# A change to a kernel

A Trainium2 kernel in Tile. Each change is traced through the code before it is run; then its result is given, and at the end why.

## The inputs

From the reference program:

~~~python
D_MODEL = 1024
BATCH = 1
SEQ = 2048
DEPTH = 1
DEC_BATCH = 1
DEC_SEQ = 64
PAST_LEN = 1024
CHUNK = 64
D_POOL = D_MODEL // 2
N_POOL_GROUPS = 4
POOL_GROUP = D_POOL // N_POOL_GROUPS
POOL_WINDOWS = (2, 4, 8, 16)
POOL_BUF = max(POOL_WINDOWS) - 1
D_LSTM = D_MODEL - D_POOL
N_HEADS = 4
HEAD_DIM = D_LSTM // N_HEADS
D_MIX = D_POOL + D_LSTM
D_IN = D_POOL + 4 * D_LSTM + 2 * N_HEADS
D_FF = 2816
CONV_W = 3
CONV_BUF = CONV_W - 1
EPS = 1e-6
kernel_name = 'hymba_pool_mlstm_convffn_stream'
_drawn_inputs = setup_inputs
def setup_inputs(seed: int = 0) -> dict:
    key = jax.random.key(seed)
    ks = jax.random.split(key, 32)
    f32 = jnp.float32
    nrm = lambda k, s, sc: jax.random.normal(k, s, f32) * sc
    b_i = nrm(ks[0], (DEPTH, N_HEADS), 0.1)
    b_f = jnp.linspace(3.0, 6.0, N_HEADS, dtype=f32)[None, :] + nrm(ks[1], (DEPTH, N_HEADS), 0.1)
    return {
        'x_prompt': nrm(ks[2], (BATCH, SEQ, D_MODEL), 1.0),
        'x_sample': nrm(ks[3], (DEC_BATCH, DEC_SEQ, D_MODEL), 1.0),
        'state_pool': nrm(ks[4], (DEPTH, DEC_BATCH, POOL_BUF, D_POOL), 1.0),
        'state_mlstm_C': nrm(ks[5], (DEPTH, DEC_BATCH, N_HEADS, HEAD_DIM, HEAD_DIM), 0.1),
        'state_mlstm_n': nrm(ks[6], (DEPTH, DEC_BATCH, N_HEADS, HEAD_DIM), 0.1),
        'state_mlstm_m': jax.random.uniform(ks[7], (DEPTH, DEC_BATCH, N_HEADS), f32, 0.0, 1.0),
        'state_conv': nrm(ks[8], (DEPTH, DEC_BATCH, CONV_BUF, 2 * D_FF), 1.0),
        'c_prompt': nrm(ks[9], (BATCH, D_MODEL), 1.0),
        'c_sample': nrm(ks[10], (DEC_BATCH, D_MODEL), 1.0),
        'w_ada': nrm(ks[11], (DEPTH, D_MODEL, 6 * D_MODEL), 0.5 * D_MODEL ** -0.5),
        'b_ada': nrm(ks[12], (DEPTH, 6 * D_MODEL), 0.01),
        'g_norm1': 1.0 + nrm(ks[13], (DEPTH, D_MODEL), 0.05),
        'w_in': nrm(ks[14], (DEPTH, D_MODEL, D_IN), D_MODEL ** -0.5),
        'b_gate': jnp.concatenate([b_i, b_f], -1),
        'w_pool': nrm(ks[15], (DEPTH, N_POOL_GROUPS, POOL_GROUP, POOL_GROUP), POOL_GROUP ** -0.5),
        's_pool': 1.0 + nrm(ks[16], (DEPTH, D_POOL), 0.05),
        'g_head': 1.0 + nrm(ks[17], (DEPTH, D_LSTM), 0.05),
        'w_out': nrm(ks[18], (DEPTH, D_MIX, D_MODEL), D_MIX ** -0.5),
        'g_norm2': 1.0 + nrm(ks[19], (DEPTH, D_MODEL), 0.05),
        'w_up': nrm(ks[20], (DEPTH, D_MODEL, 2 * D_FF), D_MODEL ** -0.5),
        'w_conv': nrm(ks[21], (DEPTH, CONV_W, 2 * D_FF), CONV_W ** -0.5),
        'b_conv': nrm(ks[22], (DEPTH, 2 * D_FF), 0.01),
        'w_down': nrm(ks[23], (DEPTH, D_FF, D_MODEL), D_FF ** -0.5),
        'g_final': 1.0 + nrm(ks[24], (D_MODEL,), 0.05),
    }
def setup_inputs(seed=0):
    import zlib
    import numpy as np
    out = dict(_drawn_inputs(seed))
    spreads = {}
    factors = {'state_pool': 3.271,
     'state_mlstm_m': 7.52,
     's_pool': 5.561,
     'g_head': 8.0,
     'b_conv': 34.177,
     'state_conv': 4.354}
    for name, (base, spread) in spreads.items():
        noise = np.random.default_rng([zlib.crc32(name.encode()), seed]).standard_normal(out[name].shape)
        drawn = base * np.exp(spread * noise) if base else spread * noise
        out[name] = __import__('jax').numpy.asarray(drawn.astype(out[name].dtype))
    for name, factor in factors.items():
        out[name] = (out[name] * factor).astype(out[name].dtype)
    return out
~~~

## The kernel

This version passes the check below. Parts that the changes do not touch are left out, as marked.

~~~python
from contextlib import ExitStack
import numpy as np
import concourse.bass as bass
import concourse.tile as tile
from concourse import mybir
from concourse._compat import with_exitstack
F32 = mybir.dt.float32
F32R = mybir.dt.float32r
AF = mybir.ActivationFunctionType
ALU = mybir.AluOpType
PSUM = bass.MemoryType.PSUM
DRAM = bass.MemoryType.DRAM
# ... lines 13 to 50 left out
def tile_layer(ctx: ExitStack, tc: tile.TileContext, xT, vecs, cst, rst, w_mod, w_ada, c_rows, w_qkou, w_v, w_pool,
# ... lines 52 to 54 left out
    cp = ctx.enter_context(tc.tile_pool(name="cp", bufs=1))
    wp = ctx.enter_context(tc.tile_pool(name="wp", bufs=WB))
    large, small, third = [ctx.enter_context(tc.tile_pool(name=nm, bufs=b, space=PSUM))
# ... lines 58 to 63 left out
    dr = ctx.enter_context(tc.tile_pool(name="dr", bufs=1, space=DRAM))
# ... lines 65 to 68 left out
    rctx, actx = ExitStack(), ExitStack()
    fctx = ctx.enter_context(ExitStack())
    sp = rctx.enter_context(tc.tile_pool(name="sp", bufs=5, side="right"))
    gap = rctx.enter_context(tc.tile_pool(name="gap", bufs=1, side="right"))
    gap = gap.tile([P, 56], F32, tag="gap", name="gap")
    mx = rctx.enter_context(tc.tile_pool(name="mx", bufs=KD, side="right"))
    hp = actx.enter_context(tc.tile_pool(name="hp", bufs=KD))
    sm = actx.enter_context(tc.tile_pool(name="sm", bufs=2))
# ... lines 77 to 99 left out
    live = [0]
# ... lines 101 to 103 left out
    x0, c0 = [[t[:, i * GT:(i + 1) * GT] for t in [big(mx.tile([P, 2, TMAX], F32R, tag="mx", name=f"mx{k}"))
                                                  for k in range(4)] for i in range(2)] for _ in range(2)]
# ... lines 106 to 130 left out
        return wp.tile([P, WN], F32, tag="raw", name="raw", bufs=RB)
# ... lines 132 to 182 left out
    for g in range(NG):
# ... lines 184 to 188 left out
        o.segs = [(0, GT, 0)] + ([(GT, TMAX, 1)] if o.last else [])
# ... lines 190 to 192 left out
        for bi, (lo, hi) in enumerate(o.blks):
            for (a, b, s) in o.segs:
# ... lines 195 to 249 left out
        held = None
# ... lines 251 to 287 left out
        u.at = pos[0]
# ... lines 289 to 368 left out
            if at == 4 and not quiet and not spare:
                tick(3)
            if spare and at in (1, 3, 4, 6):
                tick(1)
        for i in (1, 3):
            tick(i)
        for gen in list(bg[2]):
            if next(gen, 0) == 0:
                bg[2].remove(gen)
    def hl_tile(k):
        return hp.tile([P, 2, TMAX], F32R, tag="hl", name=f"hl{k}")
    def mx_tile(k):
        return mx.tile([P, 2, TMAX], F32R, tag="mx", name=f"mx{k}")
    def split(dst, src, w):
        act.activation(dst[:, 0, :w], src, AF.Copy)
        dve.tensor_tensor(out=dst[:, 1, :w], in0=src, in1=dst[:, 0, :w].bitcast(F32), op=ALU.subtract)
    def sq_acc(ssum, src, T, first):
        if first:
            act.activation(ssum[:, :T], src, AF.Square)
        else:
            s = scr()
            act.activation(s[:, :T], src, AF.Square)
            dve.tensor_tensor(out=ssum[:, :T], in0=ssum[:, :T], in1=s[:, :T], op=ALU.add)
    def ssum_tile():
        return sp.tile([P, TMAX], F32, tag="ssum", name="ssum", bufs=1)
    def rstd_cols(sums, o, out):
        ps = m2_ps()
        for ti, (lo, n, s) in enumerate(o.chunks):
            for i, t in enumerate(sums):
                pe.matmul(ps[:n, ti:ti + 1], t[:, lo:lo + n], ones[:, 0:1], start=(i == 0), stop=(i == len(sums) - 1))
        for (a, b, n, s) in o.tsegs:
            dve.tensor_scalar(out=out[:n, a:b], in0=ps[:n, a:b], scalar1=1.0 / D, scalar2=EPS,
                              op0=ALU.mult, op1=ALU.add)
            pool.tensor_tensor(out=out[:n, a:b], in0=out[:n, a:b], in1=half[:n, :b - a], op=ALU.pow)
    def rstd_rows(ssum, o, out, done):
        pt, R = m2_ps(), scr()
        for ti, (lo, n, s) in enumerate(o.chunks):
            c, d = ti % 4 * 32, ti // 4 * P
            pe.matmul(pt[c:c + 32, d:d + n], ones[:, 0:32], ssum[:, lo:lo + n], start=True, stop=True)
        dve.tensor_copy(R[:, :P], pt[:, :P])
        if o.last:
            dve.tensor_copy(R[:32, P:P + TS], pt[:32, P:P + TS])
        yield
        pt = m2_ps()
        pe.transpose(pt[:, :P], R[:, :P], ident)
        if o.last:
            pe.transpose(pt[:TS, P:P + 32], R[:32, P:P + TS], ident[:32, :32])
        pv = pt.rearrange("p (c t) -> p c t", t=32)
        for (a, b, n, s) in o.tsegs:
            dve.tensor_scalar(out=out[:n, a:b], in0=pv[:n, a:b, 0], scalar1=1.0 / D, scalar2=EPS,
                              op0=ALU.mult, op1=ALU.add)
            pool.tensor_tensor(out=out[:n, a:b], in0=out[:n, a:b], in1=half[:n, :b - a], op=ALU.pow)
        done.append(1)
    def bcast(rs, o, box):
        rb = sp.tile([P, TMAX], F32, tag="rb", name="rb", bufs=1)
        dg = scr()
        dh = sp.tile([P, TMAX], F32R, tag="scr", name="dh")
        dl = sp.tile([P, TMAX], F32R, tag="scr", name="dl")
        for (a, b, n, s) in o.tsegs:
            lo = a * P
            w = (b - a) * n
            v = dg[:n, lo:lo + w].rearrange("p (t c) -> p t c", c=n)
            dve.tensor_tensor(out=v, in0=ident[:n, :n].unsqueeze(1).broadcast_to([n, b - a, n]),
                              in1=rs[:n, a:b].unsqueeze(2).broadcast_to([n, b - a, n]), op=ALU.mult)
            act.activation(dh[:n, lo:lo + w], dg[:n, lo:lo + w], AF.Copy)
            dve.tensor_tensor(out=dl[:n, lo:lo + w], in0=dg[:n, lo:lo + w], in1=dh[:n, lo:lo + w].bitcast(F32),
                              op=ALU.subtract)
        yield
        yield
        for (a, b, n, s) in o.tsegs:
            lo = a * P
            w = (b - a) * n
            ps = m2_ps()
            pe.matmul(ps[:, :w], ones_r[:n, :], dh[:n, lo:lo + w], start=True, stop=False)
            pe.matmul(ps[:, :w], ones_r[:n, :], dl[:n, lo:lo + w], start=False, stop=True)
            act.activation(rb[:, lo:lo + w], ps[:, :w], AF.Copy)
        box.append(rb)
        yield
    def modulate(dst, x, k, rb, G, sh, o):
        t = scr()
# ... lines 449 to 454 stand in the diff
    x2d = dr.tile([KD, P, NTOK], F32, tag="x2d", name="x2d")
    h2d = dr.tile([KD, P, FT], F32, tag="h2d", name="h2d")
    Bd = dr.tile([len(BN), 4, P, 2, FH], F32, tag="Bd", name="Bd")
    RS2 = cp.tile([P, NCH], F32, tag="RS2", name="RS2")
    pool.memset(RS2, 0.0)
    RF = cp.tile([P, 6], F32, tag="RF", name="RF")
    pool.memset(RF, 0.0)
    def load_x(k, o):
        x = scr()
        nc.sync.dma_start(out=x[:, :o.T], in_=xT[k, :, o.t0:o.t0 + o.T])
        return x
    def norm_apply(o, box, h):
        xs = [big(hl_tile(k)) for k in range(KD)]
        for k, x in enumerate(xs):
            nc.sync.dma_start(out=x[:, :o.T], in_=xT[k, :, o.t0:o.t0 + o.T])
        yield
        for k, x in enumerate(xs):
            d = hl_tile(k)
            modulate(d, x, k, box[0], G1, sh1, o)
            h.append(d)
            if k != 3:
                yield
    def stat2(o, ssum):
        out = RS2[:, 4 * o.g:4 * o.g + len(o.chunks)]
        for _ in range(12):
            yield
        rstd_cols([ssum], o, out)
        yield
    def outproj(o, mix, between):
        order = [4, 5, 6, 7, 3, 2, 1, 0]
        ssum = None if o.last else ssum_tile()
        now = Urgent(nc.vector)
        nx = [load_x(n, o) for n in (0, 1)]
        for rows in [(0, 1)] + [(n,) for n in range(2, KD)]:
            xs = nx
            Ws = [Row() for _ in rows]
            pss = [[mm_ps() for _ in o.blks] for _ in rows]
            if len(rows) == 1:
                gemm(pss[0], Ws[0], mix, o, order=order, ups=(4,))
            else:
                for W, ps in zip(Ws, pss):
                    gemm(ps, W, mix, o, ks=order[:6], order=order)
                quiet.clear()
                for W, ps in zip(Ws, pss):
                    gemm(ps, W, mix, o, ks=order[6:], order=order, late=1)
            nx = [load_x(rows[-1] + 1, o)] if rows[-1] + 1 < KD else []
            for n, x, ps in zip(rows, xs, pss):
                for (bi, pa, pb, a, b, s) in o.pieces:
                    now.scalar_tensor_tensor(out=x[:, a:b], in0=ps[bi][:, pa:pb], scalar=gt1(n, s), in1=x[:, a:b],
                                             op0=ALU.mult, op1=ALU.add)
                nc.sync.dma_start(out=x2d[n, :, o.t0:o.t0 + o.T], in_=x[:, :o.T])
            if rows[0] == 0:
                between()
                if o.last:
                    ssum = fscr("ssum")
            for n, x in zip(rows, xs):
                sq_acc(ssum, x[:, :o.T], o.T, n == 0)
        if o.last:
            bg[0].append(stat2(o, ssum))
        else:
            side.append(rstd_rows(ssum, o, RS2[:, 4 * o.g:4 * o.g + len(o.chunks)], []))
    fgroups = []
    for g in range(NFG):
        o = Grp()
        o.g, o.t0, o.T = g, g * FT, FT
        o.last = g == NFG - 1
        o.segs = [(0, TP - o.t0, 0), (TP - o.t0, FT, 1)] if o.last else [(0, FT, 0)]
        o.pieces = [(i, max(a, i * FH) - i * FH, min(b, i * FH + FH) - i * FH, max(a, i * FH), min(b, i * FH + FH), s)
                    for i in range(2) for (a, b, s) in o.segs if max(a, i * FH) < min(b, i * FH + FH)]
        fgroups.append(o)
    B = []
    def fscr(dt=F32):
        if dt in ("rb", "ssum"):
            return spare[0].tile([P, FT], F32, tag=dt, name=dt)
        return spare[0].tile([P, FT], dt, tag="fscr", name="fscr", bufs=4)
    spare = []
    class Sums:
        def __init__(self):
            self.tiles = {}
        def make(self, nm, j):
# ... lines 535 to 619 left out
        after = dict(B11=[(b11, b12, b11)], B22=[(b12, b22, b12), (b22, b22, b11)], T1=[(b21, b21, b22)])
# ... lines 621 to 670 left out
    if True:
        a1 = actx.enter_context(tc.tile_pool(name="a1", bufs=1))
        a2 = actx.enter_context(tc.tile_pool(name="a2", bufs=2))
# ... lines 674 to 903 left out
        ET = mybir.EngineType
# ... lines 905 to 964 left out
        def gate_rows(o, gt, cols):
# ... lines 966 to 997 left out
            for (a, b, s) in o.segs:
# ... lines 999 to 1066 left out
        def lstm(o, hd, qko, va, cols, mix):
# ... lines 1068 to 1071 left out
            at = a2.tile([P, TMAX], F32, tag="at", name="at")
# ... lines 1073 to 1145 left out
            sf = sm.tile([P, 5], F32, tag="sf", name="sf")
            for (a, b, n, s) in o.tsegs:
                den = nd[:n, a:b, 128]
                dve.tensor_tensor(out=sf[:n, a:b], in0=den, in1=den, op=ALU.mult)
                dve.tensor_tensor(out=sf[:n, a:b], in0=sf[:n, a:b], in1=CL[:n, a:b, 2, hd], op=ALU.max)
                dve.scalar_tensor_tensor(out=sf[:n, a:b], in0=sf[:n, a:b], scalar=EPS, in1=sq[:n, a:b],
                                         op0=ALU.mult, op1=ALU.add)
                pool.tensor_tensor(out=sf[:n, a:b], in0=sf[:n, a:b], in1=half[:n, :b - a], op=ALU.pow)
                hs = nd[:n, a:b, 0:128]
                dve.tensor_tensor(out=hs, in0=hs, in1=sf[:n, a:b].unsqueeze(2).broadcast_to([n, b - a, P]),
                                  op=ALU.mult)
            def end():
                hp = scr()
                for (a, b, n, s) in o.tsegs:
                    lo, w = a * P, (b - a) * n
                    ph = m2_ps() if o.last else mm_ps()
                    for ti in range(a, b):
                        c0 = (ti - a) * n
                        pe.transpose(ph[:, c0:c0 + n], nd[:n, ti, 0:128], ident[:n, :n])
                    act.activation(hp[:, lo:lo + w], ph[:, :w], AF.Copy, scale=GH[:, hd:hd + 1])
                dve.scalar_tensor_tensor(out=hp[:, :T], in0=th[:, :T], scalar=1.0, in1=hp[:, :T],
                                         op0=ALU.add, op1=ALU.mult)
                split(mix, hp[:, :T], T)
            if hd < NH - 1:
                ends.append(end)
            else:
                for _ in range(5 - len(o.segs)):
                    yield
                end()
            yield
        def poolmix(o, gi, ps, mix):
            act, dve = Urgent(nc.scalar), Urgent(nc.vector)
            w = 2 << gi
            u = a1.tile([P, UE], F32, tag="u", name="u")
            s1 = a1.tile([P, UE], F32, tag="s1", name="s1")
            s2 = a1.tile([P, UE], F32, tag="s2", name="s2")
            E = UE if o.last else 16 + GT
            pool.tensor_copy(u[:, 0:16], UH[:, 0, gi, :])
            uo = (16, GT + 32)
            for (bi, pa, pb, a, b, s) in o.pieces:
                d0 = uo[s] + a - (GT if s else 0)
                act.activation(u[:, d0:d0 + b - a], ps[bi][:, pa:pb], AF.Copy)
            if o.last:
                pool.tensor_copy(u[:, 16 + GT:32 + GT], UH[:, 1, gi, :])
                pool.tensor_copy(PO[:, 0, gi, :], u[:, GT + 1:GT + 16])
                pool.tensor_copy(PO[:, 1, gi, :], u[:, UE - 15:UE])
            else:
                pool.tensor_copy(UH[:, 0, gi, :], u[:, GT:GT + 16])
            cur, sh, st = u, 1, 1
            bufs = [s1, s2]
            for i in range(gi + 1):
                nx = bufs[i % 2]
                dve.tensor_tensor(out=nx[:, st:E], in0=cur[:, st:E], in1=cur[:, st - sh:E - sh], op=ALU.add)
                cur = nx
                sh *= 2
                st += sh
            yield
            df = scr()
            for (a, b, s) in o.segs:
                d0 = uo[s]
                n = b - a
                if o.g == 0:
                    dve.tensor_tensor(out=df[:, 0:16], in0=cur[:, 16:32],
                                      in1=C[:, C_CNT + 16 * gi:C_CNT + 16 * gi + 16], op=ALU.mult)
                    dve.tensor_tensor(out=df[:, 0:16], in0=df[:, 0:16], in1=u[:, 16:32], op=ALU.subtract)
                    a, d0, n = 16, 32, n - 16
                dve.scalar_tensor_tensor(out=df[:, a:b], in0=cur[:, d0:d0 + n], scalar=1.0 / w, in1=u[:, d0:d0 + n],
                                         op0=ALU.mult, op1=ALU.subtract)
            split(mix, df[:, :o.T], o.T)
            yield
        def nothing():
            pass
        def leave():
            drain(1, 2, 3, 4)
            nc.sync.dma_start(out=o_pool, in_=PO)
            nc.sync.dma_start(out=o_C[:, 0], in_=SP[0])
            nc.sync.dma_start(out=o_C[:, 1], in_=SN)
            nc.sync.dma_start(out=o_m[0], in_=M[:, GT:GT + 1])
            nc.sync.dma_start(out=o_m[1], in_=M[:, TMAX + 1:TMAX + 2])
            actx.close()
# ... lines 1226 to 1231 stand in the diff
                bg[4].append(weight_sums())
            if o.g > 0:
                bg[3].append(ada(2 + o.g))
            if o.g == 0:
                with tc.manual_schedule(engines={ET.PE, ET.Activation, ET.DVE, ET.Pool}):
                    ps_v = first()
                    dve.tensor_copy(M[:, GT + 1:GT + 2], RV[:, 2:3])
                    dve.tensor_scalar(out=GH, in0=V[:, V_GH:V_GH + NH], scalar1=0.5, scalar2=None, op0=ALU.mult)
# ... lines 1240 to 1245 stand in the diff
            if o.g == 0:
                t = scr()
                nc.sync.dma_start(out=t[:P, :NH], in_=cst[:P, NCST + 512:NCST + 512 + NH])
                dve.tensor_copy(E_r, t[:P, :NH])
            if o.g == 0:
                bg[3].append(ada(2, quarter))
            if o.last:
                xs = [t[:, j * FH:(j + 1) * FH] for t in [big(mx_tile(k)) for k in range(4)] for j in range(3)]
            elif o.g:
                xs = rows_of(groups[o.g + 1])
            mix = [None] * NH + [mx_tile(NH + hd) for hd in range(NH)]
            box, hn = [], []
            q1 = None
            for hd in range(NH):
                qko = proj_qko(o, h, q1)
                q1 = proj_q(o, h) if o.g == 0 and hd == 0 else None
                if o.g == 0 and hd == 0:
                    xs = rows_of(groups[1])
                    t = scr()
                    tc.keep_in_program_order(nc.sync.dma_start(out=t[:, :512], in_=w_pool.rearrange("p g c -> p (g c)")))
                    for gi in range(4):
                        act.activation(WPT[:, gi * P:(gi + 1) * P], t[:, gi * P:(gi + 1) * P], AF.Copy,
                                       scale=V[:, V_SP + gi:V_SP + gi + 1])
                    side.append(fold())
                if o.g == 1 and hd == 0:
                    nc.sync.dma_start(out=SS, in_=st_C)
                    nc.sync.dma_start(out=UH[:, 1], in_=st_pool)
                if hd == 0:
                    drain(0)
                bg[0].append(lstm(o, hd, qko, va, cols, mix[4 + hd]))
                if hd == 0:
                    if o.last:
                        bg[1].append(norm_h(fgroups[0], xs, lambda dt: sp.tile([P, TMAX], dt, tag="scr", name="scr")))
                    else:
                        bg[1].append(norm1(groups[o.g + 1], xs, box))
            drain(3)
            while side:
                extra()
            quiet.append(1)
            mix[:NH] = [mx_tile(gi) for gi in range(NH)]
            for gi in U_ORDER:
                ps = proj(o, h)
                pg = poolmix(o, gi, ps, mix[gi])
                next(pg)
                bg[2].append(pg)
            drain(1)
            if o.last:
                outproj(o, mix, leave)
            else:
                bg[1].append(norm_apply(groups[o.g + 1], box, hn))
# ... lines 1296 to 1301 stand in the diff
    turn.update(mm=[third] * 2 + [large] * 4, m2=[small] * 2)
    PT = TP - fgroups[-1].t0
    EX = 2 + PT + 2 + TS
    UC = f1.tile([P, 2 * NF, 2], F32, tag="UC", name="UC")
    pool.memset(UC, 0.0)
    OC = f2.tile([P, 2, 2 * NF, 2], F32, tag="OC", name="OC")
    ahead[:] = [7, 4, WB, 1]
    live[0] = sum(u.w is not None for u in pend)
    todo = []
    def do(n=1):
        for _ in range(n):
            if todo:
                todo.pop(0)()
    def both_of(a, b):
        return lambda: (a(), b())
    def ext_tile(o, f, tag):
        ext = f1.tile([P, EX], F32, tag="e" + tag, name="e" + tag, bufs=EB)
        pool.tensor_copy(ext[:, 0:2], UC[:, f, :])
        if o.last:
            pool.tensor_copy(ext[:, PT + 2:PT + 4], V[:, V_SC + 2 * f:V_SC + 2 * f + 2])
        return ext
    def wc(j, f):
        return V[:, V_WC + 44 * j + f:V_WC + 44 * j + f + 1]
    def conv_scale(o, f, ext, tag):
        if o.last:
            pool.tensor_copy(OC[:, 0, f, :], ext[:, PT:PT + 2])
            pool.tensor_copy(OC[:, 1, f, :], ext[:, EX - 2:EX])
        else:
            pool.tensor_copy(UC[:, f, :], ext[:, FT:FT + 2])
        E = EX - 2 if o.last else FT
        t = f1.tile([P, EX], F32, tag="t", name="t" + tag, bufs=3)
        act.activation(t[:, :E], ext[:, 2:2 + E], AF.Identity, scale=wc(2, f), bias=V[:, V_BC + f:V_BC + f + 1])
        return t
    def conv_tap(o, f, ext, t, j):
        E = EX - 2 if o.last else FT
        dve.scalar_tensor_tensor(out=t[:, :E], in0=ext[:, j:j + E], scalar=wc(j, f), in1=t[:, :E],
                                 op0=ALU.mult, op1=ALU.add)
    def spans(o, half):
        return [(pa, pb, a + 2 + 2 * s) for (i, pa, pb, a, b, s) in o.pieces if i == half]
    later = []
    def behind():
        while later:
            later.pop(0)()
    def product(bk, Bo, nm, first):
        pump()
        settle()
        U = get_unit()
        if first:
            bk.start(FH)
        for kc in range(4):
            for pi, (a, b) in enumerate(PASSES):
                pe.matmul(bk.t[:, :FH], U[:, a, kc * P:(kc + 1) * P], Bo.at(nm, kc, b),
                          start=(first and kc == 0 and pi == 0), stop=(kc == 3 and pi == 2), skip_group_check=not first)
            if kc % 2:
                tick(0)
        live[0] -= 1
        behind()
    def plus(o, half, ext, u, bk):
        for (a, b, d) in spans(o, half):
            dve.tensor_tensor(out=ext[:, d:d + b - a], in0=bk.t[:, a:b], in1=u[:, a:b], op=ALU.add)
    def copied(o, half, ext, bk):
        for (a, b, d) in spans(o, half):
            act.activation(ext[:, d:d + b - a], bk.t[:, a:b], AF.Copy)
    class Bank:
        wide = 0
        def __init__(self):
            self.t = mm_ps()
        def start(self, w):
            self.wide = w
    free = []
    def take(seeded=False):
        while len(free) + len(used) < 6:
            free.append(Bank())
        i = next((i for i, bk in enumerate(free) if bk.wide >= FH), 0) if seeded else 0
        bk = free.pop(i)
        used.append(bk)
        if seeded and bk.wide < FH:
            pe.matmul(bk.t[:, :FH], ones_r, B[-1].at("B11", 0, 0), start=True, stop=True)
            bk.start(FH)
        return bk
# ... lines 1382 to 1424 left out
    class Pair:
# ... lines 1426 to 1503 left out
        def gate(self):
# ... lines 1505 to 1508 left out
            for (a, b, s) in self.o.segs:
# ... lines 1510 to 1567 left out
        def split_hi(self):
            self.d = f2.tile([P, 2, FT], F32R, tag="av", name="av", bufs=AVB)
            for (a, b, s) in self.o.segs:
                act.activation(self.d[:, 0, a:b], self.tg[:, a + 2 * s:b + 2 * s], AF.Copy)
            self.av[self.i] = self.d
        def split_lo(self):
            for (a, b, s) in self.o.segs:
# ... lines 1575 to 1599 left out
        tiles = [(t, min(P, FT - t)) for t in range(0, FT, P)]
# ... lines 1601 to 1620 left out
        tiles = [(t, min(P, hi - t)) for t in range(lo, hi, P)]
# ... lines 1622 to 1692 left out
    ET = mybir.EngineType
    fctx.enter_context(tc.manual_schedule(engines={ET.PE, ET.Activation, ET.DVE, ET.Pool}))
    def rows_add(o, n, lo, hi, bk):
        for (a, b, s) in o.segs:
# ... lines 1697 to 1790 left out
    for o in fgroups:
        Bo = B[o.g]
        held = None
        for pi, part in enumerate(PARTS[o.g]):
# ... lines 1795 to 1849 left out
            def down_end(n, bks, secs):
# ... lines 1851 to 1856 left out
                if ends and n == KD - 1:
                    sq7 = fscr()
                    for (a, b, s) in o.segs:
# ... lines 1860 to 1979 left out
~~~

## The check

Each version is built for the chip and then run in the instruction-level simulator with its race detector on. The run must end, and the outputs must be finite and agree with the reference within bounds. A version can fail by a data race, a semaphore race, a deadlock, NaN or inf, wrong values, a read of memory that it has not written, or a refusal by the build. The simulator fills memory that was never written with NaN and refuses most reads of bytes that still belong to an earlier tile. Tile gives a tile its slot at its first write; tiles of one tag take their slots in the order in which the code first writes them, while other ready work may be reordered; a deadlock over slots is found when the kernel is built. The race detector takes semaphore waits and drains, with what follows from them, as order. Queue order serves between TensorE's matmuls and transposes, except in the row-tile case below; on another engine it does not order a compute instruction's write after an earlier compute instruction's read, whatever the distance. It also counts as data races, when nothing orders them, two engines on one PSUM bank and 32-partition quadrant, reads included; two matmuls from different row tiles of one tiling mode into one bank and quadrant; and two Pool instructions in which different Q7 cores both read or both write the same 16 partitions, the cores being counted from each operand's start partition. A wait on an engine's compute instruction covers its earlier compute instructions. Most reads of SBUF or PSUM bytes last written under another tensor's name are refused, padding included.

## Change 1, to the kernel above

~~~diff
--- before.py
+++ after.py
@@ -449,6 +449,7 @@
         for (a, b, s) in o.segs:
             dve.scalar_tensor_tensor(out=t[:, a:b], in0=x[:, a:b], scalar=G[:, k, s:s + 1], in1=rb[:, a:b],
                                      op0=ALU.mult, op1=ALU.mult)
+        for (a, b, s) in o.segs:
             act.activation(dst[:, 0, a:b], t[:, a:b], AF.Identity, bias=sh(k, s))
             dve.scalar_tensor_tensor(out=dst[:, 1, a:b], in0=t[:, a:b], scalar=sh(k, s),
                                      in1=dst[:, 0, a:b].bitcast(F32), op0=ALU.add, op1=ALU.subtract)
@@ -1226,6 +1227,7 @@
             spare.append(fctx.enter_context(tc.tile_pool(name="f1", bufs=1)))
             B.append(Sums())
             bg[1].append(norm_sums(fgroups[0], B[0], fscr))
+        ctl = ExitStack()
         for o in groups:
             drain(1)
             if o.g == 1:
@@ -1240,6 +1242,7 @@
                     small_inputs()
                     cols = []
                     va = proj_v(o, h, cols)
+                ctl.enter_context(tc.manual_schedule(engines={ET.DVE, ET.Activation, ET.Pool}))
             else:
                 cols = []
                 va = proj_v(o, h, cols)
@@ -1296,6 +1299,7 @@
                 outproj(o, mix, nothing)
             h = hn
         drain(1, 2, 3, 4)
+        ctl.close()
         rctx.close()
     f1 = spare[0]
     f2 = fctx.enter_context(tc.tile_pool(name="f2", bufs=1, side="right"))
~~~

### Trace

1. Hunks in order.
 - `modulate`: the segment loop is cut in two. All `t` products are now issued first, then the pairs writing `dst[:, 0]` and `dst[:, 1]`. It touches the tags `scr`, `rb` and `hl`.
 - `ctl = ExitStack()`: a new empty context; no buffers.
 - `ctl.enter_context(tc.manual_schedule(engines={ET.DVE, ET.Activation, ET.Pool}))`, in the `o.g == 0` branch: three engines are held to code order for the rest of the group loop. PE and DMA issue stay free.
 - `ctl.close()`, after `drain(1, 2, 3, 4)` and before `rctx.close()`.

2. Values in `modulate`. For a one-segment group, `o.segs` is `[(0, GT, 0)]`, so the sequence is unchanged. For the last group it is `(0, GT, 0), (GT, TMAX, 1)`. Each `t[:, a:b]` is written before it is read, and the two ranges are disjoint. Column `s` of `G` and `sh(k, s)` stay paired with their segment. Operands and dtypes are untouched, so values are the same.

3. Does code order hold up where `modulate` takes a slot? `norm_apply` opens `xs` with 8 `hl` tiles, and `hp` has `bufs=KD`, which is 8 for D_MODEL 1024. Then `d = hl_tile(k)` needs a ninth slot, the one of `x_0`. Its first write is `act.activation(dst[:, 0, a:b], ...)`, which must wait for every read of `x_0`.

4. Old loop for the last group under fixed DVE order: product of segment 0, then `dst[:, 1]` of segment 0, then product of segment 1. The second waits for ACT on `dst[:, 0]`, ACT waits for the slot, and the slot waits for the third, which stands behind the second. That is a cycle. New loop: both products come first, `x_0` is fully read, ACT takes the slot, and DVE follows. At k = 1, 4 and 7 the same holds with `x_k`. Closed by the first hunk's added `for (a, b, s) in o.segs:`.

5. Same question for `rb`, with `bufs=1`. `bcast` for group g+1 writes it by ACT, and `norm_apply` of g+1 reads it. The next `bcast` belongs to a `norm1` appended one iteration later, after `drain(1)` at the loop head. Readers precede the next writer in code order, so this closes.

6. `poolmix` uses `u`, `s1` and `s2` from `a1` with `bufs=1`, and the generator stops at its first `yield` while `u` and `cur` are still to be read. Could the next `poolmix` write `u` first? The next `proj(o, h)` comes before the next `next(pg)`, and the tick body has `for gen in list(bg[2]): if next(gen, 0) == 0:`, which issues the second half. The caller of that tick inside `proj` is left out; if it runs there, code order is right.

7. `scr` has 5 slots. In `bcast`, `dg`, `dh` and `dl` take three; `dg` ends before the two yields, and `dh` and `dl` are read by PE afterwards. In `outproj`, the first pair holds `xs` (2), then `nx` (1), then one scratch in `sq_acc`: four. PE is free and DMA is free, so stores of `x` can release slots. How many `scr` tiles the left-out generators hold across the same ticks cannot be counted. No printed pair forms a cycle.

8. `mx` has 8 slots. For a middle group the printed order is `xs = rows_of(...)`, four `mix` tiles for heads, then four for `poolmix`. If `rows_of` takes `mx` tiles, the `poolmix` splits wait for `norm1` to have read `xs`. `norm1` enters `bg[1]` at `hd == 0`, and three further heads tick before `U_ORDER`; `drain(1)` comes only after it. The bodies of `norm1` and `rows_of` are left out, so whether the last read of `xs` precedes the first `split` is undecided.

9. Nesting: `ctl` is entered after the inner four-engine `with` has ended, so the two do not overlap. `leave` closes `actx` while `ctl` is open, a different stack. `ctl.close()` precedes the later `fctx.enter_context(tc.manual_schedule(...))`. `ET` is bound earlier in the same function. Closed.

10. Races and hardware rules: no new operand, engine or tile exists. Ordering across engines and PSUM banks still comes from tracked dependencies; the Trainium skill requires a semaphore even for a same-engine read after write on VectorE, and fixed issue order removes no tracked dependency. Nothing here yields NaN or altered numbers.

11. Weighing: the only plausible failure is a slot cycle found at build, because code order replaces reordering on three engines. The riskiest access is the ACT write of `dst[:, 0]` into the slot of `x_k` for the two-segment group, closed by the split loop. The remaining doubt is the unprinted order of `norm1`, `norm_h` and `lstm` against `mx` and `scr`. The forecast is a pass, with deadlock as the alternative.

Verdict before the run: it passes the check (chance of passing: 66 in 100).

### Result

The version passed the check.

## Why change 1 passed

A near version deadlocked:

~~~text
DeadlockException: Deadlock detected!
Tile hl0_5507 (needed by I-5510, InstActivation from kernel.py::452) is waiting for a slot of tag 'hl' of pool 'hp' (bufs=8); all of that tag's slots are held by hl0_5459, hl1_5460, hl2_5461, hl3_5462, hl4_5463, hl5_5464, hl6_5465, hl7_5466.
Tile raw_5682 (needed by I-5683, InstDMACopy from kernel.py::291) is waiting for a slot of tag 'raw' (without tag= or offset=, a tile's tag is its name) of pool 'wp' (bufs=5); all of that tag's slots are held by raw_5557, raw_5574, raw_5615, raw_5632, raw_5665.
[cut]
~~~

From that version to this one:

~~~diff
--- before.py
+++ after.py
@@ -450,4 +450,5 @@
             dve.scalar_tensor_tensor(out=t[:, a:b], in0=x[:, a:b], scalar=G[:, k, s:s + 1], in1=rb[:, a:b],
                                      op0=ALU.mult, op1=ALU.mult)
+        for (a, b, s) in o.segs:
             act.activation(dst[:, 0, a:b], t[:, a:b], AF.Identity, bias=sh(k, s))
             dve.scalar_tensor_tensor(out=dst[:, 1, a:b], in0=t[:, a:b], scalar=sh(k, s),
~~~

The weak place is `modulate` for the last group, whose `o.segs` has two entries. `norm_apply` fills all 8 `hl` slots (`bufs=KD`) with `xs`. `d = hl_tile(k)` therefore needs the slot of an `x` that must first be fully read, and takes it at the first write, the activation into `dst[:, 0, a:b]`.

The near version differs only in lacking the added second `for (a, b, s) in o.segs:`. Held in code order, DVE there has the product of segment 0, then the `dst[:, 1]` write, then the product of segment 1. The last of these reads `x`, yet stands behind the second, which waits for the activation, which waits for that slot. The message matches: `hl0_5507`, needed by InstActivation I-5510, waits while `hl0_5459` to `hl7_5466` hold all 8 slots. That the group is the last is likely, since one segment has no such cycle. The waiting `raw` tile is likely a consequence.

The added loop puts both products, hence all reads of `x`, before the activation. The rule is from the code and message: under fixed engine order, a slot's last reader must precede, on its own engine, whatever waits for that slot. The earlier passing kernel had the unsplit loop, but there DVE was not held to order across the group loop, so the second product could move ahead.

On a chip. No chip run of this version is shown, and a pass in the simulator leaves that open.

The trace in hindsight. The forecast was right. Step 4 decided it: it derived the near version's cycle before the message was seen, and step 3's count of 8 `xs` tiles plus a ninth is what the message lists. Step 6 misplaces one thing: the printed loop over `bg[2]` is not in the body of `tick`, since it directly follows an unconditional `for i in (1, 3):` that calls `tick(i)`; it ends a function that calls `tick` and whose header is left out. Step 6 still rests on whether `proj` runs that function, step 5 on the left-out body of `norm1`, and steps 7 and 8 on left-out generators. The pass settles the doubts of steps 7 and 8 about `scr` and `mx` as far as build-time deadlock goes: no slot cycle was found.

To carry over. When engines are newly held to code order, check each loop over segments whose output takes a slot from a full tag: every read of the tile being replaced must come before the first instruction, on the same engine, that waits for the new tile.
